# A change to a kernel

A Trainium2 kernel in raw Bass. Each change is traced through the code before it is run; then its result is given, and at the end why.

## The inputs

From the reference program:

~~~python
D_MODEL = 1024
BATCH = 1
SEQ = 1024
DEPTH = 2
GRID_W = 64
CTX_LEN = 256
BRANCH = 256
MIX_WIDTH = 4 * BRANCH
CONV_K = 3
ATT_HEADS = 4
ATT_KV_HEADS = 2
HEAD_DIM = 64
ROPE_THETA = 10000.0
Q_BLOCK = 128
HG_HEADS = 4
HG_DK = BRANCH // HG_HEADS
HG_DV = BRANCH // HG_HEADS
HG_CHUNK = 64
FN_GROUPS = 4
FN_DIM = BRANCH // FN_GROUPS
EPS = 1e-6
IN_SPLITS = (256, 256, 256, 256,
             256, 128, 128, 256,
             256, 256, 256, 256, 256,
             256, 256)
IN_COLS = 3584
DEPTH_2 = 1
N_ATTN_HEADS = 16
QK_NOPE_DIM = 64
QK_ROPE_DIM = 32
V_HEAD_DIM = 64
Q_LORA_RANK = 384
KV_LORA_RANK = 256
ATTN_SCALE = (QK_NOPE_DIM + QK_ROPE_DIM) ** -0.5
N_SSD_HEADS = 16
SSD_HEAD_DIM = 64
SSD_GROUPS = 2
HEADS_PER_GROUP = N_SSD_HEADS // SSD_GROUPS
SSD_STATE = 128
SSD_CONV = 5
SSD_CHUNK = 128
D_INNER = N_SSD_HEADS * SSD_HEAD_DIM
GN = SSD_GROUPS * SSD_STATE
XBC_WIDTH = D_INNER + 2 * GN
ATTN_WIDTH = N_ATTN_HEADS * V_HEAD_DIM
D_FF = 2816
FFN_CONV = 3
def setup_inputs(seed=0):
    out = dict(first_inputs(seed))
    for name, value in second_inputs(seed + 1).items():
        if name != "x":
            out[name + "_2"] = value
    return out
def setup_inputs(seed=0):
    import zlib
    import numpy as np
    out = dict(_drawn_inputs(seed))
    spreads = {}
    factors = {'ctx': 8.0,
     'c_ctx': 6.066,
     'q_norm_g': 8.0,
     'k_norm_g': 8.0,
     'hgrn_lb': 5.538,
     'hgrn_norm_g': 3.657,
     'ctx_2': 3.024,
     'q_norm_2': 8.0,
     'ssd_conv_b_2': 5.704,
     'ssd_d_2': 7.409,
     'ffn_conv_b_2': 8.0}
    for name, (base, spread) in spreads.items():
        noise = np.random.default_rng([zlib.crc32(name.encode()), seed]).standard_normal(out[name].shape)
        drawn = base * np.exp(spread * noise) if base else spread * noise
        out[name] = __import__('jax').numpy.asarray(drawn.astype(out[name].dtype))
    for name, factor in factors.items():
        out[name] = (out[name] * factor).astype(out[name].dtype)
    return out
~~~

## The kernel

This version passes the check below. Parts that the changes do not touch are left out, as marked.

~~~python
import numpy as np
import concourse.bass as bass
import concourse.mybir as mybir
from contextlib import ExitStack
from concourse.alu_op_type import AluOpType as ALU
ACT = mybir.ActivationFunctionType
AX = mybir.AxisListType
F32 = mybir.dt.float32
U32 = mybir.dt.uint32
F32R = mybir.dt.float32r
P = 128
D = 1024
KD = D // P
CTX, LAT = 256, 1024
T = CTX + LAT
NT, CT_, = T // P, CTX // P
BR = 256
EPS = 1e-6
HD = 64
HALF = 512
ALL_BLOCKS = [(0, CTX), (CTX, HALF), (CTX + HALF, HALF)]
LAT_BLOCKS = ALL_BLOCKS[1:]
# ... lines 23 to 37 left out
A_A = A_W + W_SLOTS * W_BYTES
A_B = A_A + NT * D * 4
A_R = A_B + NT * D * 4
A_C = A_R + 77 * 1024
# ... lines 42 to 49 left out
    def sems(self, *names):
        self.n += 1
        return [self.nc.alloc_semaphore(f"{n}_{self.n}") for n in names]
    def done(self, sems):
        self.nc.clear_and_free_semaphores(list(sems))
        self.nc.all_engine_barrier(sem_only=True)
class Layout:
    def __init__(self, k, offset, end):
        self.k, self.o, self.end = k, offset, end
    def __call__(self, name, shape, dt=F32):
        size = int(np.prod(shape[1:])) * 4
        size = (size + 31) // 32 * 32
        assert self.o + size <= self.end, (name, self.o + size - self.end)
        t = self.k.at(name, shape, self.o, dt)
        self.o += size
        return t
class WeightStream:
    def __init__(self, k, chunks, limit, then):
        self.k, self.chunks, self.limit, self.then = k, chunks, limit, then
        self.ring = [k.at(f"w{i}", [P, KD * HALF], A_W + i * W_BYTES) for i in range(W_SLOTS)]
        self.landed = [k.nc.alloc_semaphore(f"weights_landed{i}") for i in range(W_SLOTS)]
        self.products = k.nc.alloc_semaphore("products")
        self.count = 0
        self.end = {}
        self.loaded = 0
        self.taken = 0
    def take(self, n):
        first = self.taken
# ... lines 78 to 81 left out
        _, kt, cols = self.chunks[c]
# ... lines 83 to 98 left out
        src = self.chunks[c][0]
# ... lines 100 to 170 left out
        self.first, self.n_moves = KD, n_moves
# ... lines 172 to 191 left out
    def bank(self, m):
        return self.k.ps[:, 6 + m % 2, :]
# ... lines 194 to 224 left out
        def link(ins):
            ins.then_inc(self.chain, 1)
            n[0] += 1
            dve.wait_ge(self.chain, n[0])
# ... lines 229 to 283 left out
def project_split(k, jobs, *rooms, moves=(), beside=None, banks=8):
    nc, ws, ps = k.nc, k.ws, k.ps
    NX, NW = 2, 3
# ... lines 287 to 343 left out
    def landed(engine, n, upto=99):
        for by in done_of:
# ... lines 346 to 406 left out
                dve.tensor_tensor(xl[i % NX][:, 0:s["tn"]], x_of(s), xh[i % NX][:, 0:s["tn"]].bitcast(F32),
                                  ALU.subtract).then_inc(x_low, 1)
# ... lines 409 to 443 left out
def modulate_normalize(k, tiles, xt, gain):
    nc, ws, ps, d = k.nc, k.ws, k.ps, k.d
    mods, nt = k.mods, len(tiles)
    lay, rows = Layout(k, A_R, A_C), Layout(k, A_B, A_R)
# ... lines 448 to 458 left out
    def bank(n, half):
        return 4 + 2 * (n % 2) + half
    with nc.Block() as block:
        @block.sync
        def _(sp):
            for i, name in enumerate(("c", "c_ctx", "c_2", "c_ctx_2")):
                src = d[name] if len(d[name].shape) == 1 else d[name][0]
# ... lines 466 to 472 left out
        def _(dve):
            def scale(n):
# ... lines 475 to 493 left out
            turned = ps[:, 2, 0:4 * KD].rearrange("p (j q s) -> p j q s", j=2, q=KD)
# ... lines 495 to 559 left out
    k.done(sems + x_in + mods.sems)
class Heads(Beside):
    NH, NQ, HALVES = 6, 4, ((0, 5), (5, 10))
    def __init__(self, k, layer, qkv, qt, kt, v, lay, first):
        self.k, self.layer, self.qkv, self.qt, self.kt, self.v, self.first = k, layer, qkv, qt, kt, v, first
        NH = self.NH
# ... lines 566 to 571 left out
        (self.tables_in, self.chain, self.squared, self.summed, self.mean_done, self.rooted, self.rotated, self.transposed,
         self.out, self.values) = self.sems = k.sems(
# ... lines 574 to 579 left out
    def load(self, sp):
        d, NH = self.k.d, self.NH
        for h in range(NH):
            g = d["q_norm_g"] if h < self.NQ else d["k_norm_g"]
            sp.dma_start(self.gains[:, h, :], g[self.layer:self.layer + 1, :].to_broadcast([P, HD])).then_inc(self.tables_in, 16)
        for t, n in ((self.cos, 0), (self.sin, 1)):
# ... lines 586 to 592 stand in the diff
        stat = self.stat
        for s in range(self.steps):
            for t in self.reduce_at.get(s + 1, ()):
# ... lines 596 to 598 left out
                if t >= 2:
                    act.wait_ge(self.summed, t - 1)
                act.activation(self.sq[t % 2][:, :, :], self.heads(t), ACT.Square).then_inc(self.squared, 1)
# ... lines 602 to 612 stand in the diff
                act.wait_ge(self.mean_done, half + 1)
                act.activation(stat[:, a:b, :], stat[:, a:b, :], ACT.Sqrt).then_inc(self.rooted, 1)
            if s - 2 in self.tile_at:
                t = self.tile_at[s - 2]
                act.wait_ge(self.transposed, t + 1)
                act.copy(self.qt[0:HD, :, t * P:(t + 1) * P],
                         self.k.ps[0:HD, 6, :].rearrange("p (h c) -> p h c", h=self.NQ))
                act.copy(self.kt[0:HD, :, t * P:(t + 1) * P],
                         self.k.ps[0:HD, 7, 0:2 * P].rearrange("p (h c) -> p h c", h=2)).then_inc(self.out, 1)
            yield
    def dve(self, dve, landed):
        n = [0]
        NH, stat = self.NH, self.stat
        def link(ins):
            ins.then_inc(self.chain, 1)
            n[0] += 1
            dve.wait_ge(self.chain, n[0])
# ... lines 630 to 633 left out
        def part(t, p):
# ... lines 635 to 648 left out
            if p == 2:
                link(dve.tensor_tensor(self.t2[:, :, :], x2, c, ALU.mult))
                link(dve.tensor_tensor(x1, o1, self.t1[:, :, :], ALU.subtract))
                dve.tensor_tensor(x2, o2, self.t2[:, :, :], ALU.add).then_inc(self.rotated, 1)
# ... lines 653 to 660 stand in the diff
                if t in (4, 9):
                    a, b = self.HALVES[t // 5]
                    dve.wait_ge(self.summed, t + 1)
                    dve.tensor_scalar(stat[:, a:b, :], stat[:, a:b, :], 1.0 / HD, EPS, ALU.mult, ALU.add
                                      ).then_inc(self.mean_done, 1)
            if s - 1 in self.root_at:
                half = self.root_at[s - 1]
                a, b = self.HALVES[half]
                dve.wait_ge(self.tables_in, 16 * (NH + 2))
# ... lines 670 to 697 left out
def recurrence(k, qk, a, v, o, sums, outputs, lay, mods=None):
    nc, ps, d = k.nc, k.ps, k.d
# ... lines 700 to 703 left out
    first = want.index(True)
# ... lines 705 to 714 left out
    with nc.Block() as block:
# ... lines 716 to 721 left out
        def _(pool):
            def subtract(r, u, g):
# ... lines 724 to 884 left out
        def _(pe):
# ... lines 886 to 918 left out
            def outputs_of(r, u):
# ... lines 920 to 926 left out
                for h in range(4):
                    c, out = h // 2, ps[:, 6 + h % 2, h // 2 * HD:(h // 2 + 1) * HD]
                    pe.matmul(out, r.sc[:, h % 2, c, :], v[:, t, h * HD:(h + 1) * HD], start=(c == 0), stop=False,
                              skip_group_check=True)
# ... lines 931 to 963 left out
def recurrence_norm(k, layer, o, stat, yt, t_from, lay, moves):
    nc, ps, d = k.nc, k.ps, k.d
    gain = lay("gain", [P, 2])
    moved, gain_in, mean_done, rooted, inverted, scaled, transposed, evacuated = sems = k.sems(
# ... lines 968 to 1010 left out
    k.done(sems)
def mixer_layer(k, layer, XT, YT):
# ... lines 1013 to 1019 left out
    def fm(cols, dst, do, toks, ct0=0):
        return dict(mode="fm", x=x, kt=KD, cols=cols, toks=toks, do=do,
                    dst=lambda s, n: dst(s + ct0)[:, toks[n][0]:toks[n][0] + toks[n][1]])
    def tm(cols, dst, do, toks):
        return dict(mode="tm", x=x, kt=KD, cols=cols, toks=toks, do=do, dst=dst)
# ... lines 1025 to 1031 stand in the diff
    rows = [k.at(f"qkv{i}", [P, NT // 2, HALF], yt + 4 * i * T * 4) for i in range(2)]
    def qkv(t, end=None):
        r = rows[t // 5]
        return r[:, t % 5, :] if end is None else r[:, t % 5:t % 5 + end - t, :]
    heads = Heads(k, layer, qkv, qt, kt, v, spare(), KD + 1)
    project_split(k, [tm(HALF, lambda s, n: qkv(n), "copy", all_tiles),
                      fm(BR, lambda c: YT[:, 2 + c, :], "silu", ALL_BLOCKS),
                      dict(fm(HALF, lambda s: gate[:, s % 2, :], "copy", ALL_BLOCKS), second="times_silu",
# ... lines 1040 to 1055 stand in the diff
    done_rows = d["branches"].rearrange("(c p) t -> p c t", p=P)
    project_split(k, [dict(fm(HALF, lambda s: fu[:, s, :] if s < 2 else YT[:, 4 + s, :], "copy", ALL_BLOCKS), silu_from=2)],
                  Layout(k, lay.o, A_C), moves=[(done_rows[:, 2:4, :], YT[:, 2:4, :])], beside=conv)
    lay = Layout(k, A_R + 2 * T * 4, A_C)
    fourier(k, fu, YT, ctx_out, lay, [(done_rows[:, 0:2, :], YT[:, 0:2, :])])
    lay = Layout(k, A_R, A_C)
    a = [lay(f"a{i}", [P, 2, T]) for i in range(2)]
# ... lines 1063 to 1071 left out
                      tm(BR, lambda s, n: v[:, n, :], "copy", all_tiles)],
                  Layout(k, A_B, A_B + 4 * T * 4), Layout(k, lay.o, A_C), beside=gates)
    lay = Layout(k, rest, A_C)
# ... lines 1075 to 1080 left out
def latents_prepare(k, raw, cqT, ckvT, krT, dt, lay, lay2, tables):
    nc, ps, d = k.nc, k.ps, k.d
# ... lines 1083 to 1088 left out
    (in_, squared, mean_done, rooted, chain, scaled, transposed, out_act, out_dve) = sems = k.sems(
# ... lines 1090 to 1123 left out
            def link(ins):
                ins.then_inc(chain, 1)
                n[0] += 1
                dve.wait_ge(chain, n[0])
# ... lines 1128 to 1188 left out
    nc, ps, d = k.nc, k.ps, k.d
# ... lines 1190 to 1194 left out
    ready, copied, swapped, turned, first_half, second_half = sems = k.sems(
        "products_ready", "plain_copied", "swapped", "turned", "first_half", "second_half")
# ... lines 1197 to 1250 left out
        self.sems = k.sems("pair_weights_in0", "pair_weights_in1", "pair_products", "pair_out", "rope_placed",
                           "rows_zeroed", "rows_set", "values_high", "values_low")
# ... lines 1253 to 1255 left out
        self.pv_done, self.q_high, self.q_low, self.k_high, self.k_low = pv_done, q_high, q_low, k_high, k_low
# ... lines 1257 to 1265 left out
        ps, ckvT, cqT = self.k.ps, self.ckvT, self.cqT
# ... lines 1267 to 1287 left out
        ps, Q, Kt, vh = self.k.ps, self.Q, self.Kt, self.V[p % 2][0]
# ... lines 1289 to 1317 left out
        t0 = 4 * (g - 5)
# ... lines 1319 to 1362 left out
        for high, low in V:
# ... lines 1364 to 1370 left out
        self.k, self.dt, self.w_end, self.tot, self.eac, self.acT, self.first = k, dt, w_end, tot, eac, acT, 1
# ... lines 1372 to 1374 left out
        self.ones = lay("ones", [P, P])
        self.ac_high = lay("ac_high", [P, LAT // P, 4, 8], F32R)
        self.split = lay("ac_parts", [P, LAT // P, 4, 4, 8])
# ... lines 1378 to 1382 left out
        for dst, src in ((self.bias, d["ssd_dt_bias_2"]), (self.alog, d["ssd_a_log_2"])):
# ... lines 1384 to 1392 left out
        def link(ins):
            ins.then_inc(self.chain, 1)
            n[0] += 1
            dve.wait_ge(self.chain, n[0])
# ... lines 1397 to 1427 left out
        for half in range(2):
# ... lines 1429 to 1448 left out
        ps = self.k.ps
# ... lines 1450 to 1469 left out
def ssd_scan(k, xs, bt, ct, btm, dt, acT, tri, w_end, tot, eac, y, skip, lay, lay2, room):
    nc, ps, d = k.nc, k.ps, k.d
    NLT = LAT // P
# ... lines 1473 to 1475 left out
    U = NT
    xw = [[room(f"xw{w}{i}", [P, D]) for i in range(2)] for w in range(2)]
    S = [[room(f"s{w}{i}", [P, D]) for i in range(2)] for w in range(2)]
# ... lines 1479 to 1486 left out
     placed, z_ready, exped, w_ready, diag_done, y_out) = sems = k.sems(
# ... lines 1488 to 1661 left out
            def add(t, g, what, done=off_added):
                yt = y[:, t, half(g)]
                if (t, g) in y_at:
                    dve.wait_ge(*y_at[t, g])
                else:
                    first = min(t, NLT - 1 - t)
                    dve.wait_ge(skipped, 4 * first + (2 if t >= NLT // 2 else 0) + g + 1)
                dve.tensor_tensor(yt, what, yt, ALU.add).then_inc(done, 1)
                count[done] += 1
                y_at[t, g] = (done, count[done])
# ... lines 1672 to 1749 left out
def ffn_up(k, XT, G, rooms):
    nc, ps, d, ws = k.nc, k.ps, k.d, k.ws
    NX, NW, NB = 3, 2, LAT // HALF
# ... lines 1753 to 1767 left out
        ws.end[c] = base + PER * (i + 1)
# ... lines 1769 to 1903 left out
    nc, ps, d, ws = k.nc, k.ps, k.d, k.ws
# ... lines 1905 to 1910 left out
    even, odd = lay("even", [P, 2, M]), lay("odd", [P, 2, M])
    both = [[lay(f"sum{i}", [P, 257]), lay(f"difference{i}", [P, 257])] for i in range(2)]
    (tab_in, moved, folded, channels, mid_ready, z_act, z_dve, chain, gated) = sems = k.sems(
        "tables_in", "moved", "folded", "channels", "middle_ready", "z_by_act", "z_by_dve", "dve_chain", "gated")
# ... lines 1915 to 1922 left out
        ws.end[chunk_ctx] = ws.count
# ... lines 1924 to 1928 left out
        ws.end[chunk_lat[b]] = ws.count
    lat = fu[:, :, CTX:T]
    def z_of(n):
        kind, t = items[n]
# ... lines 1933 to 2002 left out
            def link(ins):
                ins.then_inc(chain, 1)
                n[0] += 1
                dve.wait_ge(chain, n[0])
# ... lines 2007 to 2042 left out
    def begin(self, first, last, bank, lay, col=0):
        k, ws = self.k, self.k.ws
        self.first, self.last, self.bank, self.col = first, last, bank, slice(col, col + P)
# ... lines 2046 to 2055 left out
        d, row = self.k.d, i * HALF
        which = 0 if row < 3 * D else 1 if row < M2 else 2
        off = row - (0, 3 * D, M2)[which]
        src = (d["b_mod"][0:1, :], d["b_mod"][1:2, :], d["b_mod_2"][0:1, :])[which]
# ... lines 2060 to 2065 left out
        k, ws, c, j = self.k, self.k.ws, self.chunks[i], i - self.first
        bank = self.bank(j)
# ... lines 2068 to 2081 left out
        k, ws, c, j = self.k, self.k.ws, self.chunks[i], i - self.first
# ... lines 2083 to 2095 left out
class Rooms:
    def __init__(self, *rooms):
        self.rooms = rooms
    def __call__(self, name, shape, dt=F32):
        size = (int(np.prod(shape[1:])) * 4 + 31) // 32 * 32
        room = next(r for r in self.rooms if r.o + size <= r.end)
        return room(name, shape, dt)
# ... lines 2103 to 2106 left out
        self.k, self.y, self.turned, self.gain, self.attn = k, y, turned, gain, attn
# ... lines 2108 to 2116 left out
        self.sems = self.sems + self.z_in
# ... lines 2118 to 2212 left out
def project_normalize(k, y, kt, tiles, sizes, xt, mod_cols, gain, lay, gates, post=None, pre=None, stored=None, beside=None):
    nc, ps, d, ws = k.nc, k.ps, k.d, k.ws
# ... lines 2215 to 2258 left out
    sems = k.sems("rows_in", "cols_in", "squared", "rooted", "dve_chain", "scaled", "transposed", "evac_act", "evac_dve",
                  "gate_ready", "x_high", "x_low", "w_high", "w_low", "drained_act", "drained_dve", "gated", "squares_spent")
# ... lines 2261 to 2263 left out
    sems = sems + x_in
    if stored is None:
        stored = k.sems(*[f"sum_stored{i}" for i in range(NS)])
        sems = sems + stored
# ... lines 2268 to 2277 left out
        who, count = drained_of[n]
# ... lines 2279 to 2287 left out
        for kind, j in order:
# ... lines 2289 to 2302 left out
    before = [list(range(nf))] + groups
# ... lines 2304 to 2315 left out
            def link(ins):
                ins.then_inc(chain, 1)
                chained[0] += 1
                dve.wait_ge(chain, chained[0])
                return chained[0]
# ... lines 2321 to 2367 left out
            def add(n):
                w, x = tiles[n], xs[n % NS]
                dve.wait_ge(x_in[n % NS], 16 * (n // NS + 1))
                if w["res"]:
                    if post is not None:
                        dve.wait_ge(gated, n - nf + 1)
                    else:
                        wait_drained(dve, n)
                    step_ready[n, "sum"] = link(dve.tensor_tensor(x[:, :], tmp[(n - nf) % NB][:, :], x[:, :], ALU.add))
                    store_ready[n] = chained[0]
# ... lines 2378 to 2436 left out
                dve.tensor_tensor(xl[i % NX][:, 0:s["tn"]], y(s["kk"], s["t0"], s["tn"]),
                                  xh[i % NX][:, 0:s["tn"]].bitcast(F32), ALU.subtract).then_inc(x_low, 1)
# ... lines 2439 to 2608 left out
                sp.dma_start(xs[n % NS][:, :], tiles[n]["src"]).then_inc(x_in[n % NS], 16)
# ... lines 2610 to 2634 left out
        self.k, self.LB, self.a, self.key, self.first = k, layer > 0, a, key, first
        self.e = [lay(f"e{i}", [P, T]) for i in range(2)]
        self.ones = lay("ones", [P, 1])
        self.lbp = lay("lbp", [P, 2, 4])
        self.g = lay("g", [P, 8, 4])
        self.lb_in, self.dve_chain, self.bounds, self.magnitude, self.shifted, self.act_chain = self.sems = k.sems(
            "bounds_in", "gates_dve_chain", "bounds_ready", "magnitude", "shifted", "gates_act_chain")
# ... lines 2642 to 2651 left out
        def link(ins, sem=self.dve_chain):
            ins.then_inc(sem, 1)
            counts[sem] = counts.get(sem, 0) + 1
            dve.wait_ge(sem, counts[sem])
# ... lines 2656 to 2705 left out
        count = [0]
        def link(ins):
            ins.then_inc(self.act_chain, 1)
            count[0] += 1
            act.wait_ge(self.act_chain, count[0])
# ... lines 2711 to 2760 left out
        self.bank, self.keys_bank = 2 * direction, 4 + direction
# ... lines 2762 to 2772 left out
        first = self.qk[:, self.direction, self.order[u], :, :]
# ... lines 2774 to 2777 left out
def latent_attention(k, units, lay, scale, pairs):
    nc, ps = k.nc, k.ps
    NPT, NPR, LAG = 2, 4, 3
    kh = [lay(f"k_high{i}", [P, T], F32R) for i in range(2)]
    kl = [lay(f"k_low{i}", [P, T], F32R) for i in range(2)]
    qh = [lay(f"q_high{i}", [P, HALF], F32R) for i in range(2)]
    ql = [lay(f"q_low{i}", [P, HALF], F32R) for i in range(2)]
    prh = [lay(f"probs_high{i}", [P, HALF], F32R) for i in range(NPR)]
    prl = [lay(f"probs_low{i}", [P, HALF], F32R) for i in range(NPR)]
    mx = [lay(f"mx{i}", [P, 4]) for i in range(2)]
    rec = lay("rec", [P, HALF])
    pt = [pairs.krT[:, i * HALF:(i + 1) * HALF] for i in range(NPT)]
# ... lines 2790 to 2793 left out
    U, KEYS = len(units), T // P
    NQ = HALF // P
# ... lines 2796 to 2803 left out
    with nc.Block() as block:
# ... lines 2805 to 2810 left out
            def keys_low(kid, piece):
                w = units[2 * kid]
                a, b = w["rows_max"]
                s = slice(piece * (T // 2), (piece + 1) * (T // 2))
                if piece == 0:
                    pool.wait_ge(k_high, kid + 1)
                    if kid >= 2:
                        pool.wait_ge(st_ready, KEYS * 2 * (kid - 1))
                ins = pool.tensor_tensor(kl[kid % 2][a:b, s], w["k"][a:b, s], kh[kid % 2][a:b, s].bitcast(F32), ALU.subtract)
                ins.then_inc(k_low if piece else k_low_half, 1)
                pool.wait_ge(k_low if piece else k_low_half, kid + 1)
            def queries_low(u):
                w = units[u]
                a, b = w["rows"]
                pool.wait_ge(q_high, u + 1)
                if u >= 2:
                    pool.wait_ge(st_ready, KEYS * (u - 1))
                pool.tensor_tensor(ql[u % 2][a:b, :], w["q"][a:b, :], qh[u % 2][a:b, :].bitcast(F32),
                                   ALU.subtract).then_inc(q_low, 1)
                pool.wait_ge(q_low, u + 1)
# ... lines 2831 to 2856 left out
        def _(pe):
# ... lines 2858 to 2871 left out
            def turn(u):
                r = units[u]["row"]
                pe.wait_ge(maxed, NQ * (u + 1))
                if u >= 1:
                    pe.wait_ge(row_set, u)
                pairs.wait_bank(pe, u)
                for i in range(NQ):
                    mm = pe.matmul(ps[r:r + 1, 3, i * P:(i + 1) * P], mx[u % 2][:, i:i + 1], k.ident[:, :],
                                   start=True, stop=True)
                mm.then_inc(turned, 1)
            def scores(u, i):
                w = units[u]
                r0, r1 = w["rows_max"]
# ... lines 2885 to 2892 left out
                keys = slice(i * P, (i + 1) * P)
                hi, lo = kh[w["kid"] % 2][r0:r1, keys], kl[w["kid"] % 2][r0:r1, keys]
# ... lines 2895 to 2897 left out
            def pv(u, i):
                g = KEYS * u + i
                if i == 0 and u >= 2:
                    pe.wait_ge(normed, u - 1)
                if i == 0:
                    pairs.wait_values(pe, u // 4)
                pe.wait_ge(probs_low, g + 1)
                vh, vl = units[u]["v"](i)
                o = ps[:, 6 + u % 2, :]
                pe.matmul(o, vh, prh[g % NPR][:, :], start=(i == 0), stop=False)
                pe.matmul(o, vl, prh[g % NPR][:, :], start=False, stop=False)
                pe.matmul(o, vh, prl[g % NPR][:, :], start=False, stop=(i == KEYS - 1)).then_inc(pv_done, 1)
# ... lines 2910 to 2973 left out
        def _(dve):
            n = [0]
            pairs.constant_rows(dve)
            def link(ins):
                ins.then_inc(chain, 1)
                n[0] += 1
                dve.wait_ge(chain, n[0])
            def maxima(u, i):
                dve.wait_ge(s_ready, NQ * u + i + 1)
                if i == 0 and u >= 2:
                    dve.wait_ge(turned, u - 1)
                src = ps[:, 0:3, :].rearrange("p a b -> p (a b)")[:, 0:T]
                dve.tensor_reduce(mx[u % 2][:, i:i + 1], src, AX.X, ALU.max).then_inc(maxed, 1)
            def row(u):
                r = units[u]["row"]
                dve.wait_ge(turned, u + 1)
                if u >= 2:
                    dve.wait_ge(st_ready, KEYS * (u - 1))
                dve.wait_ge(q_low, u + 1)
                dve.tensor_scalar(qh[u % 2][r:r + 1, :], ps[r:r + 1, 3, :], -1.0, None, ALU.mult).then_inc(row_high, 1)
                dve.wait_ge(row_high, u + 1)
                dve.scalar_tensor_tensor(ql[u % 2][r:r + 1, :], ps[r:r + 1, 3, :], -1.0,
                                         qh[u % 2][r:r + 1, :].bitcast(F32), ALU.mult, ALU.subtract).then_inc(row_set, 1)
            def normalise(u):
                w = units[u]
                a, b = (64, 0) if w["odd"] else (0, 64)
                bank = 6 + u % 2
                dve.wait_ge(pv_done, KEYS * (u + 1))
                link(dve.reciprocal(rec[a:a + 64, :], ps[b:b + 64, bank, :]))
                dve.tensor_tensor(w["out"], ps[a:a + 64, bank, :], rec[a:a + 64, :], ALU.mult).then_inc(normed, 1)
                dve.wait_ge(normed, u + 1)
            for u in range(U):
                for i in range(NQ):
                    maxima(u, i)
                    if i == 1 and u >= 2:
                        normalise(u - 2)
                row(u)
# ... lines 3011 to 3141 stand in the diff
            def link(ins):
# ... lines 3143 to 3186 stand in the diff
    def __init__(self, k, layer, u, gate, lay):
        self.k, self.layer, self.u, self.gate, self.first = k, layer, u, gate, 0
        self.taps = lay("taps", [P, 2, 3])
        self.t = lay("convolved", [P, 2, T])
        self.taps_in, self.chain = self.sems = k.sems("taps_in", "conv_chain")
# ... lines 3192 to 3195 left out
    def dve(self, dve, landed):
        taps, n = self.taps, [0]
        def link(ins):
            ins.then_inc(self.chain, 1)
            n[0] += 1
            dve.wait_ge(self.chain, n[0])
# ... lines 3202 to 3216 left out
def first(k):
# ... lines 3218 to 3224 left out
def build_program(nc, d, out):
    k = K(nc, d, out)
    k.base = (nc.sbuf_base + 31) // 32 * 32
    with ExitStack() as ctx:
# ... lines 3229 to 3233 left out
        scratch = lambda: Layout(k, A_R, A_C)
# ... lines 3235 to 3237 left out
        def rows(name, t):
# ... lines 3239 to 3257 left out
def second_block(k, XA, rows, tile):
# ... lines 3259 to 3279 left out
    Q = [lay(f"q{i}", [P, LAT]) for i in range(2)]
# ... lines 3281 to 3287 left out
    units = []
    for p in range(NH2 // 2):
        for odd in range(2):
            for b in range(2):
                units.append(dict(
                    rows=(0, P) if odd else (0, 96), rows_max=(0, P) if odd else (0, 97), row=32 if odd else 96,
                    odd=odd, nq=HALF, nk=T, q=Q[odd][:, b * HALF:(b + 1) * HALF], k=Kt[odd][:, :], kid=2 * p + odd,
# ... lines 3295 to 3414 left out
~~~

## The check

Each version is built for the chip and then run in the instruction-level simulator with its race detector on. The run must end, and the outputs must be finite and agree with the reference within bounds. A version can fail by a data race, a semaphore race, a deadlock, NaN or inf, wrong values, a read of memory that it has not written, or a refusal by the build. The simulator fills memory that was never written with NaN and refuses most reads of bytes that still belong to an earlier tile. The race detector takes semaphore waits and drains, with what follows from them, as order. Queue order serves between TensorE's matmuls and transposes, except in the row-tile case below; on another engine it does not order a compute instruction's write after an earlier compute instruction's read, whatever the distance. It also counts as data races, when nothing orders them, two engines on one PSUM bank and 32-partition quadrant, reads included; two matmuls from different row tiles of one tiling mode into one bank and quadrant; and two Pool instructions in which different Q7 cores both read or both write the same 16 partitions, the cores being counted from each operand's start partition. A wait on an engine's compute instruction covers its earlier compute instructions. Most reads of SBUF or PSUM bytes last written under another tensor's name are refused, padding included.

## Change 1, to the kernel above

~~~diff
--- before.py
+++ after.py
@@ -586,7 +586,7 @@
             sp.dma_start(t[:, :, :], d["rope1"][n].rearrange("(t p) f -> p t f", p=P)).then_inc(self.tables_in, 16)
     def free(self, engine, half):
         engine.wait_ge(self.transposed, self.HALVES[half][1])
-        engine.wait_ge(self.values, 4 * (half + 1))
+        engine.wait_ge(self.values, half + 1)
     def heads(self, t, a=0, b=6):
         return self.qkv(t)[:, a * HD:b * HD].rearrange("p (h e) -> p h e", h=b - a)
     def act(self, act, landed):
@@ -602,11 +602,7 @@
             if s + 1 in self.root_at:
                 half = self.root_at[s + 1]
                 a, b = self.HALVES[half]
-                for g in range(2):
-                    for e in (0, 2):
-                        for t in ((a, b),):
-                            src = self.qkv(a, b)[:, :, (self.NH + g) * HD:(self.NH + g + 1) * HD]
-                            act.copy(self.v[:, a:b, g, e * HD:(e + 1) * HD], src).then_inc(self.values, 1)
+                act.copy(self.v[:, a:b, :], self.qkv(a, b)[:, :, self.NH * HD:(self.NH + 2) * HD]).then_inc(self.values, 1)
             if s in self.root_at:
                 half = self.root_at[s]
                 a, b = self.HALVES[half]
@@ -653,8 +649,6 @@
         for s in range(self.steps):
             if s == 0:
                 dve.memset(self.kt[HD:HD + 1, :, :], 1.0)
-                for g in range(2):
-                    dve.memset(self.v[:, :, g, HD:2 * HD], 1.0)
             for t in self.reduce_at.get(s, ()):
                 dve.wait_ge(self.squared, t + 1)
                 dve.tensor_reduce(stat[:, t, :], self.sq[t % 2][:, :, :], AX.X, ALU.add).then_inc(self.summed, 1)
@@ -1025,7 +1019,7 @@
     lay = Layout(k, A_R, A_C)
     yt = A_A if YT is k.buf[0] else A_B
     qt, kt = lay("qt", [P, 4, T]), lay("kt", [P, 2, T])
-    v = lay("v", [P, NT, 2, 3 * HD])
+    v = lay("v", [P, NT, 2 * HD])
     scratch = lay.o
     spare = lambda: Layout(k, yt + 6 * T * 4, yt + KD * T * 4)
     gate, u = YT[:, 0:2, :], YT[:, 4:6, :]
@@ -1040,16 +1034,12 @@
                            free=lambda engine: heads.free(engine, 0)),
                       dict(fm(HALF, lambda s: u[:, s % 2, :], "copy", ALL_BLOCKS), second="times",
                            free=lambda engine: heads.free(engine, 1))], Layout(k, lay.o, A_C), beside=heads, banks=6)
-    def part(h, t0, tn):
-        g, odd = h // 2, h % 2
-        return dict(odd=odd, v=lambda i: v[:, i, g, odd * HD:odd * HD + P],
-                    out=YT[odd * HD:(odd + 1) * HD, 2 + g, t0:t0 + tn])
-    units = [dict(kid=h // 2, nk=T, q=qt[0:HD, h, t0:t0 + tn], k=kt[:, h // 2, :], parts=[part(h, t0, tn)])
-             for h in range(4) for t0, tn in LAT_BLOCKS]
+    units = [dict(kid=g, nk=T, nq=tn, q=[qt[0:HD, 2 * g + odd, t0:t0 + tn] for odd in range(2)], out=YT[:, 2 + g, t0:t0 + tn])
+             for g in range(2) for t0, tn in LAT_BLOCKS]
     if ctx_out:
-        units += [dict(kid=g, nk=CTX, q=qt[0:HD, 2 * g:2 * g + 2, 0:CTX], k=kt[:, g, :],
-                       parts=[part(2 * g + odd, 0, CTX) for odd in range(2)]) for g in range(2)]
-    branch_attention(k, units, Layout(k, scratch, A_C), spare(), HD ** -0.5)
+        units += [dict(kid=g, nk=CTX, nq=CTX, q=[qt[0:HD, 2 * g + odd, 0:CTX] for odd in range(2)], out=YT[:, 2 + g, 0:CTX])
+                  for g in range(2)]
+    branch_attention(k, units, kt, v, Layout(k, scratch, A_C), spare(), HD ** -0.5)
     lay = Layout(k, A_R, A_C)
     fu = lay("fu", [P, 2, T])
     conv = ConvBranch(k, layer, u, gate, lay)
@@ -3011,131 +3001,208 @@
             for u in range(U - 2, U):
                 normalise(u)
     k.done(sems)
-def branch_attention(k, units, lay, lay2, scale):
+def branch_attention(k, units, kt, v, lay, lay2, scale):
     nc, ps = k.nc, k.ps
-    NPT = 4
-    kh = [lay(f"k_high{i}", [P, T], F32R) for i in range(2)]
-    kl = [lay(f"k_low{i}", [P, T], F32R) for i in range(2)]
-    qh = [lay(f"q_high{i}", [P, HALF], F32R) for i in range(2)]
-    ql = [lay(f"q_low{i}", [P, HALF], F32R) for i in range(2)]
-    pt = [lay2(f"pt{i}", [P, HALF]) for i in range(NPT)]
-    mx = [lay(f"mx{i}", [P, 4]) for i in range(2)]
-    rec = lay2("rec", [P, HALF])
-    (k_high, k_low, q_high, q_low, s_ready, maxed, turned, row_high, row_set, st_ready, exped, pv_done, chain,
-     normed) = sems = k.sems("k_high", "k_low", "q_high", "q_low", "row_scores", "row_maxed", "max_turned",
-                             "max_row_high", "max_row_set", "scores", "probs", "pv", "dve_chain", "normed")
+    NPT, NSB, PART = 6, 3, 2 * P
+    k_all = [lay(f"k_low_high{i}", [P, T], F32R) for i in range(2)]
+    k_one = [lay(f"k_high_one{i}", [P, T], F32R) for i in range(2)]
+    q_two = [[lay(f"q_high_twice{i}{s}", [P, HALF], F32R) for s in range(2)] for i in range(2)]
+    q_row = [[lay(f"q_low_row{i}{s}", [P, HALF], F32R) for s in range(2)] for i in range(2)]
+    mx = [lay(f"mx{i}", [P, 2 * HALF // P], F32R) for i in range(2)]
+    ones = lay("ones", [P, HD])
+    rooms = Rooms(lay2, lay)
+    pt = [kt.rearrange("p g t -> p (g t)")[:, i * HALF:(i + 1) * HALF] for i in range(5)]
+    pt += [rooms(f"pt{i}", [P, HALF])[:, :] for i in range(NPT - len(pt))]
+    acc = [[rooms(f"acc{i}{s}", [P, HALF]) for s in range(2)] for i in range(2)]
+    late = [rooms(f"late{s}", [P, HALF]) for s in range(2)]
+    rec = late[0]
+    (k_high, k_low, k_both, q_high, q_low, set_, s_ready, maxed, row_set, st_ready, exped, pv_done, added, late_done,
+     summed, chain, inverted, normed) = sems = k.sems(
+        "k_high", "k_low", "k_both", "q_high", "q_low", "ones_set", "row_scores", "row_maxed", "max_row_set",
+        "scores", "probs", "pv", "probs_added", "late_added", "probs_summed", "dve_chain", "sums_inverted", "normed")
     U = len(units)
-    q0, k0 = [0], [0]
-    for u in units:
-        q0.append(q0[-1] + HALF // P)
-        k0.append(k0[-1] + u["nk"] // P)
-    def piece(tile, a, b, w):
-        t = tile[a:b, :]
-        return t if len(w["parts"]) == 1 else t.rearrange("p (h t) -> p h t", h=len(w["parts"]))
+    steps_of = [w["nk"] // P for w in units]
+    s0, r0 = [0], [0]
+    for w in units:
+        s0.append(s0[-1] + w["nk"] // P)
+        r0.append(r0[-1] + 2 * w["nq"] // P)
+    STEPS = [(u, i) for u in range(U) for i in range(steps_of[u])]
+    LONG = T // P
+    def tile_no(u, i, s):
+        return 2 * (s0[u] + i) + s
+    def early(u):
+        return steps_of[u] - 2 if steps_of[u] == LONG else steps_of[u]
+    def adds(u):
+        return 2 * (early(u) - 1 + (steps_of[u] == LONG))
+    a0 = [0]
+    for u in range(U):
+        a0.append(a0[-1] + adds(u))
+    def rows_at(u, i):
+        if u + 1 >= U:
+            return []
+        rows = r0[u + 2] - r0[u + 1]
+        if steps_of[u] < LONG:
+            return [2 * i, 2 * i + 1]
+        ends = [0, 1, 2, 4, 5, 6, 8, 8, 8, 8] if rows == 8 else [0, 1, 2, 3, 4, 4, 4, 4, 4, 4]
+        return list(range(ends[i - 1] if i else 0, ends[i]))
+    def row_place(u, r):
+        per = units[u]["nq"] // P
+        return r // per, r % per * P
+    def last_tile(u):
+        return tile_no(u, steps_of[u] - 1, 1)
+    ring, jobs = {}, []
+    for g, (u, i) in enumerate(STEPS):
+        for s in range(2):
+            ring[u, i, s] = len(jobs)
+            jobs.append(("tile", tile_no(u, i, s) + 1))
+        if g % 2 == 0 and g >= 2 and STEPS[g - 2][1] == 0 and STEPS[g - 2][0] >= 1:
+            ring["sum", STEPS[g - 2][0] - 1] = len(jobs)
+            jobs.append(("sum", STEPS[g - 2][0]))
+    for u in (U - 2, U - 1):
+        if ("sum", u) not in ring:
+            ring["sum", u] = len(jobs)
+            jobs.append(("sum", u + 1))
+    def bank(*job):
+        return 3 + ring[job] % NSB
+    def wait_ring(pe, *job):
+        n = ring[job] - NSB
+        if n >= 0:
+            kind, count = jobs[n]
+            pe.wait_ge(exped if kind == "tile" else inverted, count)
     with nc.Block() as block:
         @block.sync
         def _(sp):
-            k.ws.load_until(sp, k.ws.taken)
+            for u, w in enumerate(units):
+                for s in range(2):
+                    per = w["nq"] // P
+                    sp.wait_ge(maxed, r0[u] + (s + 1) * per)
+                    if u >= 2:
+                        sp.wait_ge(st_ready, last_tile(u - 2) + 1)
+                    for j in range(per):
+                        sp.dma_start(q_row[u % 2][s][HD:HD + 1, j * P:(j + 1) * P].bitcast(F32),
+                                     mx[u % 2][:, s * per + j:s * per + j + 1].bitcast(F32)).then_inc(row_set, 16)
+                if u == 0:
+                    k.ws.load_until(sp, k.ws.taken)
         @block.gpsimd
         def _(pool):
-            split = set()
-            for u, w in enumerate(units):
-                kid = w["kid"]
-                if kid not in split:
-                    split.add(kid)
-                    pool.tensor_copy(kh[kid][0:HD + 1, :], w["k"][0:HD + 1, :]).then_inc(k_high, 1)
-                    pool.wait_ge(k_high, kid + 1)
-                    pool.tensor_tensor(kl[kid][0:HD + 1, :], w["k"][0:HD + 1, :], kh[kid][0:HD + 1, :].bitcast(F32),
-                                       ALU.subtract).then_inc(k_low, 1)
+            n = 0
+            for u in range(U):
                 if u >= 2:
-                    pool.wait_ge(st_ready, k0[u - 1])
-                high, low = piece(qh[u % 2], 0, HD, w), piece(ql[u % 2], 0, HD, w)
-                pool.tensor_copy(high, w["q"]).then_inc(q_high, 1)
-                pool.wait_ge(q_high, u + 1)
-                pool.tensor_tensor(low, w["q"], high.bitcast(F32), ALU.subtract).then_inc(q_low, 1)
+                    pool.wait_ge(summed, u - 1)
+                for i in range(1, early(u)):
+                    for s in range(2):
+                        a, m = acc[u % 2][s][:, 0:units[u]["nq"]], tile_no(u, i, s)
+                        pool.wait_ge(exped, m + 1)
+                        first = a if i > 1 else pt[tile_no(u, 0, s) % NPT][:, 0:units[u]["nq"]]
+                        if i > 1:
+                            pool.wait_ge(added, n - 1)
+                        pool.tensor_tensor(a, first, pt[m % NPT][:, 0:units[u]["nq"]], ALU.add).then_inc(added, 1)
+                        n += 1
+                if steps_of[u] == LONG:
+                    for s in range(2):
+                        pool.wait_ge(late_done, 2 * u + s + 1)
+                        pool.wait_ge(added, n - 1)
+                        pool.tensor_tensor(acc[u % 2][s][:, :], acc[u % 2][s][:, :], late[s][:, :], ALU.add).then_inc(added, 1)
+                        n += 1
         @block.tensor
         def _(pe):
-            def row_scores(u, i):
-                w = units[u]
-                g = q0[u] + i
-                if i == 0:
-                    pe.wait_ge(k_high, w["kid"] + 1)
-                    pe.wait_ge(q_high, u + 1)
+            def row_scores(u, r):
+                w, (s, c) = units[u], row_place(u, r)
+                g = r0[u] + r
+                if r == 0:
+                    pe.wait_ge(k_both, w["kid"] + 1)
+                    pe.wait_ge(k_low, w["kid"] + 1)
+                pe.wait_ge(q_high, 2 * u + s + 1)
                 if g >= 1:
                     pe.wait_ge(maxed, g)
                 for b in range(0, w["nk"], HALF):
                     n = min(HALF, w["nk"] - b)
-                    mm = pe.matmul(ps[:, b // HALF, 0:n], qh[u % 2][0:HD, i * P:(i + 1) * P],
-                                   kh[w["kid"]][0:HD, b:b + n], start=True, stop=True)
+                    mm = pe.matmul(ps[:, b // HALF, 0:n], q_two[u % 2][s][:, c:c + P], k_all[w["kid"]][:, b:b + n],
+                                   start=True, stop=True)
                 mm.then_inc(s_ready, 1)
-            def turn(u):
-                pe.wait_ge(maxed, q0[u + 1])
-                if u >= 1:
-                    pe.wait_ge(row_set, u)
-                for i in range(HALF // P):
-                    mm = pe.matmul(ps[HD:HD + 1, 3, i * P:(i + 1) * P], mx[u % 2][:, i:i + 1], k.ident[:, :],
-                                   start=True, stop=True)
-                mm.then_inc(turned, 1)
-            def scores(u, i):
+            def scores(u, i, s):
                 w = units[u]
-                g = k0[u] + i
                 if i == 0:
-                    pe.wait_ge(k_low, w["kid"] + 1)
-                    pe.wait_ge(q_low, u + 1)
-                    pe.wait_ge(row_set, u + 1)
-                if g >= 2:
-                    pe.wait_ge(exped, g - 1)
-                o = ps[:, 4 + g % 2, :]
+                    pe.wait_ge(q_low, 2 * u + s + 1)
+                    pe.wait_ge(row_set, 16 * (r0[u] + (s + 1) * w["nq"] // P))
+                wait_ring(pe, u, i, s)
+                o, nq = ps[:, bank(u, i, s), 0:w["nq"]], w["nq"]
                 keys = slice(i * P, (i + 1) * P)
-                hi, lo = kh[w["kid"]][0:HD + 1, keys], kl[w["kid"]][0:HD + 1, keys]
-                pe.matmul(o, hi, qh[u % 2][0:HD + 1, :], start=True, stop=False)
-                pe.matmul(o, hi, ql[u % 2][0:HD + 1, :], start=False, stop=False)
-                pe.matmul(o, lo, qh[u % 2][0:HD + 1, :], start=False, stop=True).then_inc(st_ready, 1)
+                pe.matmul(o, k_all[w["kid"]][:, keys], q_two[u % 2][s][:, 0:nq], start=True, stop=False)
+                pe.matmul(o, k_one[w["kid"]][0:HD + 1, keys], q_row[u % 2][s][0:HD + 1, 0:nq], start=False, stop=True
+                          ).then_inc(st_ready, 1)
             def pv(u, i):
                 w = units[u]
-                g, n = k0[u] + i, w["nk"] // P
+                pe.wait_ge(exped, tile_no(u, i, 1) + 1)
                 if i == 0 and u >= 2:
                     pe.wait_ge(normed, u - 1)
-                pe.wait_ge(exped, g + 1)
-                m = HALF // len(w["parts"])
-                for j, part in enumerate(w["parts"]):
-                    mm = pe.matmul(ps[:, 6 + u % 2, j * m:(j + 1) * m], part["v"](i), pt[g % NPT][:, j * m:(j + 1) * m],
-                                   start=(i == 0 and j == 0), stop=(i == n - 1), skip_group_check=True)
+                for c in range(0, w["nq"], PART):
+                    for s in range(2):
+                        mm = pe.matmul(ps[s * HD:(s + 1) * HD, 6 + u % 2, c:c + PART], v[:, i, w["kid"] * HD:(w["kid"] + 1) * HD],
+                                       pt[tile_no(u, i, s) % NPT][:, c:c + PART], start=(i == 0 and c == 0),
+                                       stop=(i == steps_of[u] - 1), skip_group_check=True)
                 mm.then_inc(pv_done, 1)
-            len_of = lambda u: units[u]["nk"] // P
-            for i in range(HALF // P):
-                row_scores(0, i)
-            turn(0)
-            for u, w in enumerate(units):
-                n = w["nk"] // P
-                ahead = list(range(HALF // P)) if u + 1 < U else []
-                to_turn = u + 1 < U
-                for i in range(n):
-                    scores(u, i)
-                    if i >= 2:
-                        pv(u, i - 2)
-                    elif u >= 1:
-                        pv(u - 1, len_of(u - 1) - 2 + i)
-                    if ahead and i in (1, 2, 5, 6):
-                        row_scores(u + 1, ahead.pop(0))
-                    elif not ahead and to_turn:
-                        turn(u + 1)
-                        to_turn = False
-                for i in ahead:
-                    row_scores(u + 1, i)
-                if to_turn:
-                    turn(u + 1)
-            for i in range(2):
-                pv(U - 1, len_of(U - 1) - 2 + i)
+            def sums(u):
+                w = units[u]
+                if u == 0:
+                    pe.wait_ge(set_, 1)
+                pe.wait_ge(added, a0[u + 1])
+                wait_ring(pe, "sum", u)
+                for c in range(0, w["nq"], PART):
+                    for s in range(2):
+                        mm = pe.matmul(ps[s * HD:(s + 1) * HD, bank("sum", u), c:c + PART], ones[:, :],
+                                       acc[u % 2][s][:, c:c + PART], start=(c == 0), stop=True, skip_group_check=True)
+                mm.then_inc(summed, 1)
+            for n in range(r0[1]):
+                row_scores(0, n)
+            for g, (u, i) in enumerate(STEPS):
+                for s in range(2):
+                    scores(u, i, s)
+                for n in rows_at(u, i):
+                    row_scores(u + 1, n)
+                if g % 2 == 0 and g >= 2:
+                    for b in (g - 2, g - 1):
+                        pv(*STEPS[b])
+                    if STEPS[g - 2][1] == 0 and STEPS[g - 2][0] >= 1:
+                        sums(STEPS[g - 2][0] - 1)
+            for b in (len(STEPS) - 2, len(STEPS) - 1):
+                pv(*STEPS[b])
+            for u in (U - 2, U - 1):
+                if ring["sum", u] >= ring["sum", U - 1] or steps_of[u] < LONG and u == U - 2:
+                    sums(u)
         @block.scalar
         def _(act):
+            def keys(g):
+                act.copy(k_one[g][0:HD + 1, :], kt[0:HD + 1, g, :]).then_inc(k_high, 1)
+                act.copy(k_all[g][HD:P, :], kt[0:HD, g, :]).then_inc(k_both, 1)
+            def queries(u, s):
+                w = units[u]
+                if u >= 2:
+                    act.wait_ge(st_ready, last_tile(u - 2) + 1)
+                    act.wait_ge(q_low, 2 * (u - 2) + s + 1)
+                act.copy(q_two[u % 2][s][0:HD, 0:w["nq"]], w["q"][s])
+                act.copy(q_two[u % 2][s][HD:P, 0:w["nq"]], w["q"][s]).then_inc(q_high, 1)
+            keys(units[0]["kid"])
+            queries(0, 0)
+            queries(0, 1)
+            keys(1 - units[0]["kid"])
+            act.wait_ge(k_low, 2)
             for u, w in enumerate(units):
-                for i in range(w["nk"] // P):
-                    g = k0[u] + i
-                    act.wait_ge(st_ready, g + 1)
-                    if g >= NPT:
-                        act.wait_ge(pv_done, g - NPT + 1)
-                    act.activation(pt[g % NPT][:, :], ps[:, 4 + g % 2, :], ACT.Exp, scale=scale).then_inc(exped, 1)
+                for i in range(steps_of[u]):
+                    for s in range(2):
+                        m = tile_no(u, i, s)
+                        if u + 1 < U and i == 0:
+                            queries(u + 1, s)
+                        act.wait_ge(st_ready, m + 1)
+                        if m >= NPT:
+                            uu, ii = STEPS[(m - NPT) // 2]
+                            act.wait_ge(pv_done, s0[uu] + ii + 1)
+                            if ii < early(uu):
+                                act.wait_ge(added, a0[uu] + 2 * (max(ii, 1) - 1) + s + 1)
+                            else:
+                                act.wait_ge(late_done, 2 * uu + s + 1)
+                        act.activation(pt[m % NPT][:, 0:w["nq"]], ps[:, bank(u, i, s), 0:w["nq"]], ACT.Exp, scale=scale
+                                       ).then_inc(exped, 1)
         @block.vector
         def _(dve):
             n = [0]
@@ -3143,44 +3210,64 @@
                 ins.then_inc(chain, 1)
                 n[0] += 1
                 dve.wait_ge(chain, n[0])
-            def maxima(u, i):
-                w = units[u]
-                dve.wait_ge(s_ready, q0[u] + i + 1)
-                if i == 0 and u >= 2:
-                    dve.wait_ge(turned, u - 1)
+            def maxima(u, r):
+                w, g = units[u], r0[u] + r
+                dve.wait_ge(s_ready, g + 1)
+                if r == 0 and u >= 2:
+                    dve.wait_ge(row_set, 16 * r0[u - 1])
                 nb = (w["nk"] + HALF - 1) // HALF
                 src = ps[:, 0:nb, :].rearrange("p a b -> p (a b)")[:, 0:w["nk"]]
-                dve.tensor_reduce(mx[u % 2][:, i:i + 1], src, AX.X, ALU.max).then_inc(maxed, 1)
-            def row(u):
-                dve.wait_ge(turned, u + 1)
+                dve.tensor_reduce(mx[u % 2][:, r:r + 1], src, AX.X, ALU.max, negate=True).then_inc(maxed, 1)
+            def keys_low(g):
+                dve.wait_ge(k_high, g + 1)
+                dve.tensor_tensor(k_all[g][0:HD, :], kt[0:HD, g, :], k_one[g][0:HD, :].bitcast(F32), ALU.subtract
+                                  ).then_inc(k_low, 1)
+            def queries_low(u, s):
+                w = units[u]
+                dve.wait_ge(q_high, 2 * u + s + 1)
                 if u >= 2:
-                    dve.wait_ge(st_ready, k0[u - 1])
-                dve.wait_ge(q_low, u + 1)
-                dve.tensor_scalar(qh[u % 2][HD:HD + 1, :], ps[HD:HD + 1, 3, :], -1.0, None, ALU.mult).then_inc(row_high, 1)
-                dve.wait_ge(row_high, u + 1)
-                dve.scalar_tensor_tensor(ql[u % 2][HD:HD + 1, :], ps[HD:HD + 1, 3, :], -1.0,
-                                         qh[u % 2][HD:HD + 1, :].bitcast(F32), ALU.mult, ALU.subtract).then_inc(row_set, 1)
+                    dve.wait_ge(st_ready, last_tile(u - 2) + 1)
+                dve.tensor_tensor(q_row[u % 2][s][0:HD, 0:w["nq"]], w["q"][s], q_two[u % 2][s][0:HD, 0:w["nq"]].bitcast(F32),
+                                  ALU.subtract).then_inc(q_low, 1)
+            def add_late(u):
+                for s in range(2):
+                    a, b = (tile_no(u, LONG - 2 + j, s) for j in range(2))
+                    dve.wait_ge(exped, b + 1)
+                    if u >= 1:
+                        dve.wait_ge(added, a0[u])
+                    dve.tensor_tensor(late[s][:, :], pt[a % NPT], pt[b % NPT], ALU.add).then_inc(late_done, 1)
             def normalise(u):
                 w = units[u]
-                bank, m = 6 + u % 2, HALF // len(w["parts"])
-                dve.wait_ge(pv_done, k0[u + 1])
-                for j, part in enumerate(w["parts"]):
-                    a, b = (64, 0) if part["odd"] else (0, 64)
-                    c = slice(j * m, (j + 1) * m)
-                    link(dve.reciprocal(rec[a:a + 64, c], ps[b:b + 64, bank, c]))
-                    link(dve.tensor_tensor(rec[a:a + 64, c], rec[a:a + 64, c], part["out"], ALU.mult))
-                    last = dve.tensor_tensor(part["out"], ps[a:a + 64, bank, c], rec[a:a + 64, c], ALU.mult)
-                    if j + 1 < len(w["parts"]):
-                        link(last)
-                last.then_inc(normed, 1)
+                r = rec[:, 0:w["nq"]]
+                dve.wait_ge(summed, u + 1)
+                dve.wait_ge(pv_done, s0[u + 1])
+                dve.reciprocal(r, ps[:, bank("sum", u), 0:w["nq"]]).then_inc(inverted, 1)
+                dve.wait_ge(inverted, u + 1)
+                link(dve.tensor_tensor(r, r, w["out"], ALU.mult))
+                dve.tensor_tensor(w["out"], ps[:, 6 + u % 2, 0:w["nq"]], r, ALU.mult).then_inc(normed, 1)
                 dve.wait_ge(normed, u + 1)
-            for u in range(U):
-                for i in range(HALF // P):
-                    maxima(u, i)
-                    if i == 1 and u >= 2:
-                        normalise(u - 2)
-                row(u)
-            for u in range(max(U - 2, 0), U):
+            dve.memset(ones[:, :], 1.0).then_inc(set_, 1)
+            keys_low(units[0]["kid"])
+            for r in range(r0[1]):
+                maxima(0, r)
+                if r < 2:
+                    queries_low(0, r)
+                if r == 2:
+                    keys_low(1 - units[0]["kid"])
+            normalised = 0
+            for g, (u, i) in enumerate(STEPS):
+                if i == 0 and u >= 1 and steps_of[u - 1] == LONG:
+                    add_late(u - 1)
+                for m in rows_at(u, i):
+                    maxima(u + 1, m)
+                if u + 1 < U and i < 2:
+                    queries_low(u + 1, i)
+                if g % 2 and g >= 3 and STEPS[g - 3][1] == 0 and STEPS[g - 3][0] >= 1:
+                    normalise(STEPS[g - 3][0] - 1)
+                    normalised += 1
+            if steps_of[U - 1] == LONG:
+                add_late(U - 1)
+            for u in range(normalised, U):
                 normalise(u)
     k.done(sems)
 class ConvBranch(Beside):
~~~

### Trace

1. The diff, in order.
- `Heads.free`: the `values` target falls from `4*(half+1)` to `half+1`.
- `Heads.act`: four copies per half become one into `v[:, a:b, :]`.
- `Heads.dve`: the ones memsets of `v` go.
- `mixer_layer`: `v` becomes `[P, NT, 128]`; units hold two queries, `nq` and one `out`.
- `branch_attention`, allocations: `k_all`, `k_one`, `q_two`, `q_row`, `mx` in F32R, `ones`, six `pt` (five over `kt`), `acc`, `late`, and `rec = late[0]`.
- Sync: DMAs turn `mx` columns into row HD of `q_row`, on `row_set`.
- Pool: sums of probabilities (`added`).
- PE: row scores in banks 0-2, a ring in banks 3-5, pv in banks 6-7, and `sums`.
- ACT: key and query copies, exps.
- DVE: negated maxima, low parts, `add_late`, `normalise`.

2. Values. Each half increments `values` once, so `half+1` matches. The source `[P, 5, 128]` equals the destination `v[:, a:b, :]`. Only pv reads `v`, as 64-column slices, and all 128 columns are written. Closed.

3. Space. The A_R room is 78848 bytes. `qt` 20480, `kt` 10240 and `v` 5120 leave 43008. `k_all` and `k_one` take 20480, `q_two` 8192, `q_row` 8192, `mx` 64 and `ones` 256, together 37184, leaving 5824. `spare()` has 2*1280*4 = 10240 bytes, five tiles of 2048. One `pt`, four `acc` and two `late` make seven: five there and two in `lay`, leaving 1728 bytes. It fits.

4. Can an exp overwrite `kt` before it is copied? Flat `kt` has 2560 columns, five tiles of 512. ACT waits `k_low` 2, and DVE's `keys_low(1)` waits `k_high` 2; this covers every read of group 0 (tiles 0, 1 and half of 2). ACT's last read of group 1 is the `k_both` copy, after `k_high` 2. Exp m=2 is the first to touch group 1 and waits `st_ready` 3. PE issues `scores(0,1,0)` after `row_scores(1,0)`, which waits `q_high` 3, an ACT increment later than that copy. The path closes the hazard.

5. Units: with `ctx_out`, four of ten steps and two of two steps, so starts fall at g = 0, 10, 20, 30, 40, 42; without it, the first four. Long units have 8 row tiles, context units 4. `rows_at` yields 8 rows by `ends[6]`, 4 rows by `ends[4]`, and `[2i, 2i+1]` in a short unit. These totals match `r0`.

6. Ring. Step 0 uses jobs 0, 1 (banks 3, 4); step 1 uses job 2 (bank 5) and job 3, which waits `exped` 1. The sum of unit 0 is placed after step 12's tiles. Two jobs follow in step 13, and the first of step 14 waits `inverted` 1. DVE reaches `normalise(0)` at g=13, after maxima whose row scores PE has already issued; its `summed` comes from g=12. No cycle. At the end g=42 issues `sums(3)`, g=43 runs `normalise(3)`, and the job of sum 4 waits `inverted` 4. With U=4, sum 2 was issued at g=32, and the final condition leaves only sum 3.

7. Pool. A long unit has 7*2+2 = 16 adds, equal to `adds`; a short one has 2. At operation n the previous write of the same `acc` is n-2, and `pool.wait_ge(added, n - 1)` covers it. Reuse two units later waits `summed` u-1. A `pt` slot is refilled only after `pv_done` and either `added` or `late_done`: m=6 reuses tile 0 and waits `added` 1, the add that reads it. `rec` shares `late[0]`; `normalise(u)` follows `summed`, which follows `added >= a0[u+1]`, hence Pool's read of `late`. The next `add_late` follows the `normed` wait.

8. PSUM. In pv, the first matmul for each `s` clears its own quadrants of bank 6 or 7; columns 256-511 then overwrite because their bits are clear. Contractions of 65 and 128 start at partition 0, so no separate row tiles arise. Row scores wait `maxed` g before reusing banks 0-2. The Trainium skill's PSUM page makes this per bank and quadrant, and these waits satisfy it.

9. Arithmetic. `k_all` times `q_two` gives low·high + high·high; `k_one` times `q_row` gives high·low plus 1·(−max). Rounding of max to F32R is common to numerator and denominator and cancels. Softmax stays right without the old low part of the max row.

10. Do the `row_set` counts identify their DMAs? Unit 0 has `per` = 4. Sync waits `maxed` 4 and issues four DMAs, each `.then_inc(row_set, 16)`. It then waits `maxed` 8 and issues four more on the same semaphore. Sync never waits on `row_set` between them. PE, in `scores(0, 0, 0)`, waits `row_set >= 16 * (0 + 4)` = 64, meant for the first four.

11. Could something hold the second four until the first four have landed? Their condition is `maxed` 8. The maxima for rows 4-7 depend on `row_scores(0, 4..7)`, which PE issues before any `scores` and which wait only on `q_high` and `maxed`. Nothing from `row_set` enters. So eight DMAs can be in flight, and 64 can be reached with, say, three of s=0 and one of s=1. The DMA page of the Trainium skill says completion is not FIFO for an issuing engine and describes exactly this partial wait on a shared semaphore. Issue order on Sync does not close it.

12. Middle and last units. Unit 1's eight rows are made during unit 0 (last at step 6), before `scores(1, 0, 0)` waits 16*12 = 192, so the same gap recurs. Context units repeat it with 2+2. Across units it is closed: rows of unit u+1 start after PE passed the full count of unit u in `scores(u,0,1)`; DVE's wait on `16 * r0[u - 1]` is sound for that reason.

13. Consequence: the wait at 64 can be met by different increments, and the matmul may read row HD of `q_row[0][0]` before its last DMA landed. No other wait before `scores(0,0,0)` covers that landing.

14. Remaining risks: the DMA of `[P, 1]` into `[1, P]` and the F32R output of a max reduce depend on builder rules that are not printed. No rule met here refuses them.

15. Weighing. Slots, ring, PSUM flags and space close. The shared `row_set` with the half-count wait does not, in the first unit of the first layer, whatever the timing. The forecast is a semaphore race at PE's wait for 64; the unordered read of the row behind it is second, and a build refusal over the DMA shape or F32R third.

Verdict before the run: it fails with a semaphore race (chance of passing: 22 in 100).

### Result

The version failed with a semaphore race.

~~~text
SemaphoreRace: SP (I-3023) increments semaphore 107:max_row_set_81 from 64 to 80 and is not ordered after PE (I-3320)'s wait for it >= 64, which can be met by SP (I-3018) (incremented it to 16), SP (I-3019) (incremented it to 32), SP (I-3020) (incremented it to 48), SP (I-3021) (incremented it to 64) and also by SP (I-3019) (incremented it to 32), SP (I-3020) (incremented it to 48), SP (I-3021) (incremented it to 64) and this update: on hardware the wait may pass after either.
~~~

## Trying a fix

Step 10 found it: PE's wait for 64 on `row_set` is the target of `scores(0, 0, 0)`. SP I-3018 to I-3021 are the first four row DMAs; I-3023, shown raising 64 to 80, likely belongs to the second half and can replace I-3018 in the count.

~~~diff
--- before.py
+++ after.py
@@ -3125,5 +3125,5 @@
                 if i == 0:
                     pe.wait_ge(q_low, 2 * u + s + 1)
-                    pe.wait_ge(row_set, 16 * (r0[u] + (s + 1) * w["nq"] // P))
+                    pe.wait_ge(row_set, 16 * r0[u + 1])
                 wait_ring(pe, u, i, s)
                 o, nq = ps[:, bank(u, i, s), 0:w["nq"]], w["nq"]
~~~

PE now waits for the unit's full count, 128 for unit 0, so no subset of its DMAs passes. The next unit's DMAs need maxima of row scores issued after that wait. No cycle arises: each unit's row scores precede its first `scores`, and the DMAs need only those maxima and scores two units back. No space or count changes. Wrong values or a hidden race elsewhere remain the main risk. Chance of passing: 77 in 100.

The patched version failed with a data race.

~~~text
RaceCondition: Single-core race (core 0)
WRITE(kt_34_705) without proper synchronization with prior op READ(kt_34_705) which is Activation instruction #294, but this WRITE is only synchronized with Activation instructions through #293.
Prior Instruction I-4015 : ACT TensorCopy out=[dt.float32r@k_low_high1_60_2993_set+81920:[[1280, 64], [1, 1280]]] in=[dt.float32@kt_34_705_set+1280:[[2560, 64], [1, 1280]]]  update:S[k_both_81]++1
Current Instruction I-4026 : ACT Activation wait:S[scores_81]>=3 out=[dt.float32@kt_34_705_set+1024:[[2560, 128], [1, 512]]] in=[dt.float32@ps_set+2560:[[4096, 128], [1, 512]], 0, 0.125, 0] func=ActivationFunctionType.Exp  update:S[probs_81]++1
~~~

### A second try, on top of the first

The semaphore race is gone, so the first cause held; a fault it hid now shows. I-4015, ACT instruction 294, is the `k_both` copy of `keys(1)`, reading `kt` group 1. I-4026 is exp m=2, writing flat columns 1024 to 1535 of `kt`, of which 1280 to 1535 belong to group 1. `k_low` 2 follows only the earlier `k_high` 2 copy, instruction 293. Scores 3 adds nothing: `rows_at(0, 0)` is `range(0, 0)`, so PE issues no `row_scores(1, 0)` before `scores(0, 1, 0)`, against step 4, and ACT's queue does not order its own write after its read. ACT has to wait for both `k_both` copies before any exp. The wait belongs beside `k_low` 2, where it covers every `pt` slot laid over `kt`. The other printed reuses of tiles in this function have their waits.

~~~diff
--- before.py
+++ after.py
@@ -3188,4 +3188,5 @@
             keys(1 - units[0]["kid"])
             act.wait_ge(k_low, 2)
+            act.wait_ge(k_both, 2)
             for u, w in enumerate(units):
                 for i in range(steps_of[u]):
~~~

The second `k_both` increment comes from the copy that reads group 1, so all exps now follow it; `k_low` 2 still covers the remaining reads of `kt`. Both copies precede the wait on ACT and wait on nothing after it, so no deadlock arises, and `k_both` never passes 2. No space changes. Another hidden race, or values through the negated maximum and F32R rows, could still fail. Chance of passing: 80 in 100.

The patched version passed the check.

The run confirms both patches together under the check; it was not run on a chip. They cure the faults without undoing the change. The first gives up an overlap: `scores(u, 0, 0)` now also waits for the `s = 1` row DMAs. One semaphore for each half would keep it, with DVE's wait before it reuses `mx` mended to match. The second also holds exps 0 and 1, which touch group 0 alone. The second try says that ACT has to wait "before any exp"; the order is needed only before exp m=2, the first to write over group 1.

## Why change 1 failed

Two rules decide the case. The Trainium skill's DMA page says completion is not FIFO per issuing engine, so a partial count on a shared semaphore does not identify its DMAs unless the uncounted ones are ordered after that wait, or after the increments that the wait counts. On a chip too the matmul could read row `HD` before a piece of the negated maximum landed. The check's own rule is the second: on ACT, queue order does not put a write after an earlier read, whatever the distance.

Before the change, PE turned the maxima and DVE wrote the row, raising `row_set` once per unit, so PE's wait at `u + 1` was whole. The `pt` tiles had room of their own, so no exp wrote over `kt`.

The trace in hindsight. The forecast was right: steps 10 and 11 decided the first failure.

Step 4 is false: "PE issues `scores(0,1,0)` after `row_scores(1,0)`". `ends` begins `[0, 1, ...]`, so `row_scores(1, 0)` comes at step 1, after both of that step's score tiles. "The path closes the hazard" falls with it, and so does the claim in step 15 that "slots" close: the second run failed there. The patched version waits for `k_both` 2.

The patched version keeps the same DMA slices and the `negate=True` call, which settles step 14's build doubts.

To carry over. When several DMAs share one semaphore, check that each increment which a wait does not count is ordered after that wait, or after the increments that the wait counts; a wait for the first group of a larger batch is unsound when neither holds. When a buffer is reused behind a chain of waits, run the scheduling list for its first index before relying on an order.
